# Column-restricted copies in the block-doubling triangular inverse of layer 0 (ScalarE evacuation of the below-block product, VectorE predicated merge)

A Trainium2 kernel in raw Bass, reviewed for correctness before it was run.

## The reference

~~~python
import math
import functools
import jax
import jax.numpy as jnp
from jax import lax
import numpy as np
D_MODEL = 1024
BATCH = 1
SEQ = 512
DEPTH = 2
HEAD_DIM = 64
D_FF = 4 * D_MODEL
RMS_EPS = 1e-6
RWKV_HEADS = 8
RWKV_WIDTH = RWKV_HEADS * HEAD_DIM
RWKV_DECAY_LORA = 64
RWKV_A_LORA = 64
RWKV_GATE_LORA = 128
RWKV_GN_EPS = 6.4e-4
RWKV_SIZES = (RWKV_WIDTH, RWKV_WIDTH, RWKV_WIDTH, RWKV_DECAY_LORA, RWKV_A_LORA, RWKV_GATE_LORA)
RWKV_COLS = sum(RWKV_SIZES)
GDN_HEADS = 8
GDN_WIDTH = GDN_HEADS * HEAD_DIM
GDN_CONV = 4
GDN_CHUNK = 64
GDN_SIZES = (3 * GDN_WIDTH, GDN_HEADS, GDN_HEADS, GDN_WIDTH)
GDN_COLS = sum(GDN_SIZES)
EVEN_COLS = RWKV_COLS + GDN_COLS
EVEN_MIX_WIDTH = RWKV_WIDTH + GDN_WIDTH
DSA_HEADS = 8
DSA_KV_HEADS = 2
DSA_GROUP = DSA_HEADS // DSA_KV_HEADS
DSA_WIDTH = DSA_HEADS * HEAD_DIM
IDX_HEADS = 8
IDX_DIM = 64
DSA_TOPK_MAX = 256
DSA_Q_BLOCK = 128
MOBA_HEADS = 8
MOBA_WIDTH = MOBA_HEADS * HEAD_DIM
MOBA_BLOCK = 256
MOBA_TOPK = 3
MOBA_Q_BLOCK = 32
ODD_SIZES = (DSA_WIDTH, 2 * DSA_KV_HEADS * HEAD_DIM, IDX_HEADS * IDX_DIM, IDX_DIM, IDX_HEADS, MOBA_WIDTH, MOBA_WIDTH, MOBA_WIDTH)
ODD_COLS = sum(ODD_SIZES)
ODD_MIX_WIDTH = DSA_WIDTH + MOBA_WIDTH
ALIBI_HEADS = DSA_HEADS + MOBA_HEADS
kernel_name = 'hybrid_rwkv7_gdn_dsa_moba_trunk'
def split_cols(p, sizes):
    offs = np.cumsum((0,) + tuple(sizes))
    return [p[..., int(offs[i]):int(offs[i + 1])] for i in range(len(sizes))]
def rms_norm(x, g, eps=RMS_EPS):
    xf = x.astype(jnp.float32)
    y = xf * lax.rsqrt(jnp.mean(xf * xf, axis=-1, keepdims=True) + eps)
    return (y * g.astype(jnp.float32)).astype(x.dtype)
def layer_norm(x, w, b, eps=1e-6):
    xf = x.astype(jnp.float32)
    xc = xf - jnp.mean(xf, axis=-1, keepdims=True)
    y = xc * lax.rsqrt(jnp.mean(xc * xc, axis=-1, keepdims=True) + eps)
    return (y * w.astype(jnp.float32) + b.astype(jnp.float32)).astype(x.dtype)
def l2_normalize(x, eps=1e-6):
    xf = x.astype(jnp.float32)
    return (xf * lax.rsqrt(jnp.sum(xf * xf, axis=-1, keepdims=True) + eps)).astype(x.dtype)
def token_shift(x):
    return jnp.pad(x, ((0, 0), (1, 0), (0, 0)))[:, :-1]
def causal_depthwise_conv(x, w):
    K, C = w.shape
    return lax.conv_general_dilated(x, w[:, None, :].astype(x.dtype), window_strides=(1,), padding=[(K - 1, 0)], dimension_numbers=('NWC', 'WIO', 'NWC'), feature_group_count=C)
def alibi_slopes(n):
    return 2.0 ** (-8.0 * jnp.arange(1, n + 1, dtype=jnp.float32) / n)
def rwkv7_scan(r, log_w, k, v, a, b):
    B, T, H, N = r.shape
    def step(S, inp):
        r_t, w_t, k_t, v_t, a_t, b_t = inp
        sa = jnp.einsum('bhvk,bhk->bhv', S, a_t)
        S = S * w_t[:, :, None, :] + sa[..., None] * b_t[:, :, None, :] + v_t[..., None] * k_t[:, :, None, :]
        return S, jnp.einsum('bhvk,bhk->bhv', S, r_t)
    xs = tuple(jnp.moveaxis(t.astype(jnp.float32), 1, 0) for t in (r, jnp.exp(log_w), k, v, a, b))
    S0 = jnp.zeros((B, H, N, N), jnp.float32)
    _, o = lax.scan(step, S0, xs)
    return jnp.moveaxis(o, 0, 1)
def rwkv7_mix(p, mu, w0, w2, a0, a2, g2, k_k, k_a, r_k, lnx_w, lnx_b):
    B, T, _ = p.shape
    H, N = RWKV_HEADS, HEAD_DIM
    f32 = jnp.float32
    p = p + (token_shift(p) - p) * mu
    r, k, v, wd, ad, gd = split_cols(p, RWKV_SIZES)
    w_pre = (w0 + jnp.tanh(wd) @ w2).astype(f32)
    log_decay = -jnp.exp(-jax.nn.softplus(-w_pre) - 0.5)
    a = jax.nn.sigmoid(a0 + ad @ a2)
    g = jax.nn.sigmoid(gd) @ g2
    kk = l2_normalize((k * k_k).reshape(B, T, H, N))
    k = k * (1.0 + (a - 1.0) * k_a)
    def heads(t):
        return t.reshape(B, T, H, N)
    r_h, k_h, v_h, a_h = heads(r), heads(k), heads(v), heads(a)
    o = rwkv7_scan(r_h, heads(log_decay), k_h, v_h, -kk, kk * a_h)
    oc = o - jnp.mean(o, axis=-1, keepdims=True)
    o = oc * lax.rsqrt(jnp.mean(oc * oc, axis=-1, keepdims=True) + RWKV_GN_EPS)
    o = o.reshape(B, T, RWKV_WIDTH) * lnx_w.astype(f32) + lnx_b.astype(f32)
    bonus = jnp.sum((r_h * k_h * r_k).astype(f32), axis=-1, keepdims=True) * v_h.astype(f32)
    o = o + bonus.reshape(B, T, RWKV_WIDTH)
    return (o * g.astype(f32)).astype(p.dtype)
def chunk_gated_delta_rule(q, k, v, g, beta):
    B, T, H, N = q.shape
    C = GDN_CHUNK
    f32 = jnp.float32
    pad = (-T) % C
    def chunks(t):
        t = jnp.pad(t.astype(f32), [(0, 0), (0, pad)] + [(0, 0)] * (t.ndim - 2))
        t = jnp.moveaxis(t, 2, 1)
        return t.reshape((B, H, -1, C) + t.shape[3:])
    q = chunks(q) * (N ** -0.5)
    k, v = chunks(k), chunks(v)
    g = jnp.cumsum(chunks(g), axis=-1)
    beta = chunks(beta)
    causal = jnp.tril(jnp.ones((C, C), dtype=bool))
    strict = jnp.tril(jnp.ones((C, C), dtype=bool), -1)
    decay = jnp.exp(jnp.where(causal, g[..., :, None] - g[..., None, :], -jnp.inf))
    k_beta = k * beta[..., None]
    a_mat = jnp.where(strict, jnp.einsum('bhnik,bhnjk->bhnij', k_beta, k) * decay, 0.0) + jnp.eye(C, dtype=f32)
    tri = functools.partial(lax.linalg.triangular_solve, left_side=True, lower=True, unit_diagonal=True)
    u = tri(a_mat, v * beta[..., None])
    w = tri(a_mat, k_beta * jnp.exp(g)[..., None])
    qk = jnp.where(causal, jnp.einsum('bhnik,bhnjk->bhnij', q, k) * decay, 0.0)
    def step(S, inp):
        q_c, k_c, u_c, w_c, g_c, qk_c = inp
        v_new = u_c - jnp.einsum('bhck,bhkv->bhcv', w_c, S)
        o_c = jnp.einsum('bhck,bhkv->bhcv', q_c * jnp.exp(g_c)[..., None], S) + jnp.einsum('bhij,bhjv->bhiv', qk_c, v_new)
        g_last = g_c[..., -1:]
        S = S * jnp.exp(g_last)[..., None] + jnp.einsum('bhck,bhcv->bhkv', k_c * jnp.exp(g_last - g_c)[..., None], v_new)
        return S, o_c
    xs = tuple(jnp.moveaxis(t, 2, 0) for t in (q, k, u, w, g, qk))
    S0 = jnp.zeros((B, H, N, v.shape[-1]), f32)
    _, o = lax.scan(step, S0, xs)
    o = jnp.moveaxis(o, 0, 2).reshape(B, H, -1, N)[:, :, :T]
    return jnp.moveaxis(o, 1, 2)
def gated_deltanet_mix(p, conv_w, a_log, dt_bias, norm_w):
    B, T, _ = p.shape
    H, N = GDN_HEADS, HEAD_DIM
    f32 = jnp.float32
    qkv, b_in, a_in, z = split_cols(p, GDN_SIZES)
    qkv = jax.nn.silu(causal_depthwise_conv(qkv, conv_w))
    q, k, v = (t.reshape(B, T, H, N) for t in split_cols(qkv, (GDN_WIDTH, GDN_WIDTH, GDN_WIDTH)))
    q, k = l2_normalize(q), l2_normalize(k)
    beta = jax.nn.sigmoid(b_in.astype(f32))
    g = -jnp.exp(a_log.astype(f32)) * jax.nn.softplus(a_in.astype(f32) + dt_bias.astype(f32))
    o = chunk_gated_delta_rule(q, k, v, g, beta)
    o = rms_norm(o, norm_w) * jax.nn.silu(z.astype(f32)).reshape(B, T, H, N)
    return o.reshape(B, T, GDN_WIDTH).astype(p.dtype)
def dsa_attention(q, kv, iq, ik, iw, q_norm, k_norm, ln_w, ln_b, slopes):
    B, T, _ = q.shape
    H, KV, G, N = DSA_HEADS, DSA_KV_HEADS, DSA_GROUP, HEAD_DIM
    f32 = jnp.float32
    top_k = min(DSA_TOPK_MAX, T // 4)
    QB = DSA_Q_BLOCK if T % DSA_Q_BLOCK == 0 else T
    n_qb = T // QB
    q = rms_norm(q.reshape(B, T, H, N), q_norm)
    k_in, v_in = split_cols(kv, (KV * N, KV * N))
    k = rms_norm(k_in.reshape(B, T, KV, N), k_norm)
    v = v_in.reshape(B, T, KV, N)
    iq = iq.reshape(B, T, IDX_HEADS, IDX_DIM)
    ik = layer_norm(ik, ln_w, ln_b)
    iw = iw.astype(f32) * IDX_HEADS ** -0.5
    s_pos = jnp.arange(T)
    b_idx = jnp.arange(B)[:, None, None]
    m = slopes.reshape(KV, G)[None, None, :, :, None]
    def one_block(args):
        q_b, iq_b, iw_b, start = args
        t_pos = start + jnp.arange(QB)
        logits = jnp.einsum('bqhd,bsd->bqhs', iq_b, ik).astype(f32) * IDX_DIM ** -0.5
        score = jnp.einsum('bqh,bqhs->bqs', iw_b, jax.nn.relu(logits))
        score = jnp.where(s_pos[None, None, :] <= t_pos[None, :, None], score, -jnp.inf)
        _, idx = lax.top_k(score, top_k)
        k_sel = k[b_idx, idx]
        v_sel = v[b_idx, idx]
        dist = (t_pos[None, :, None] - idx).astype(f32)
        sc = jnp.einsum('bqgrn,bqsgn->bqgrs', q_b.reshape(B, QB, KV, G, N), k_sel).astype(f32) * N ** -0.5
        sc = sc - m * dist[:, :, None, None, :]
        sc = jnp.where((dist >= 0)[:, :, None, None, :], sc, -jnp.inf)
        pr = jax.nn.softmax(sc, axis=-1).astype(v.dtype)
        o = jnp.einsum('bqgrs,bqsgn->bqgrn', pr, v_sel)
        return o.reshape(B, QB, DSA_WIDTH)
    def blocks(t):
        return jnp.moveaxis(t.reshape((B, n_qb, QB) + t.shape[2:]), 1, 0)
    o = lax.map(one_block, (blocks(q), blocks(iq), blocks(iw), jnp.arange(n_qb) * QB))
    return jnp.moveaxis(o, 0, 1).reshape(B, T, DSA_WIDTH)
def moba_attention(q, k, v, q_norm, k_norm, slopes):
    B, T, _ = q.shape
    H, N, BS, QB = MOBA_HEADS, HEAD_DIM, MOBA_BLOCK, MOBA_Q_BLOCK
    f32 = jnp.float32
    n_kb = -(-T // BS)
    t_pad = n_kb * BS
    n_sel = min(MOBA_TOPK, n_kb - 1)
    pad = ((0, 0), (0, t_pad - T), (0, 0), (0, 0))
    q = jnp.pad(rms_norm(q.reshape(B, T, H, N), q_norm), pad)
    k = jnp.pad(rms_norm(k.reshape(B, T, H, N), k_norm), pad)
    v = jnp.pad(v.reshape(B, T, H, N), pad)
    k_bh = jnp.transpose(k.reshape(B, n_kb, BS, H, N), (0, 3, 1, 2, 4))
    v_bh = jnp.transpose(v.reshape(B, n_kb, BS, H, N), (0, 3, 1, 2, 4))
    k_mean = jnp.mean(k_bh.astype(f32), axis=3)
    scale = N ** -0.5
    b_idx = jnp.arange(B)[:, None, None, None]
    h_idx = jnp.arange(H)[None, None, :, None]
    def one_block(args):
        q_b, start = args
        t_pos = start + jnp.arange(QB)
        own = start // BS
        k_own = lax.dynamic_slice_in_dim(k, own * BS, BS, axis=1)
        v_own = lax.dynamic_slice_in_dim(v, own * BS, BS, axis=1)
        dist = (t_pos[:, None] - (own * BS + jnp.arange(BS))[None, :]).astype(f32)
        sc = jnp.einsum('bqhn,bshn->bqhs', q_b, k_own).astype(f32) * scale - slopes[None, None, :, None] * dist[None, :, None, :]
        sc = jnp.where((dist >= 0)[None, :, None, :], sc, -jnp.inf)
        if n_sel == 0:
            pr = jax.nn.softmax(sc, axis=-1).astype(v.dtype)
            return jnp.einsum('bqhs,bshn->bqhn', pr, v_own)
        gate = jnp.einsum('bqhn,bhjn->bqhj', q_b.astype(f32), k_mean)
        gate = jnp.where(jnp.arange(n_kb) < own, gate, -jnp.inf)
        _, sel = lax.top_k(gate, n_sel)
        k_sel = k_bh[b_idx, h_idx, sel]
        v_sel = v_bh[b_idx, h_idx, sel]
        sel_pos = sel[..., None] * BS + jnp.arange(BS)
        dist_sel = (t_pos[None, :, None, None, None] - sel_pos).astype(f32)
        sc_sel = jnp.einsum('bqhn,bqhjsn->bqhjs', q_b, k_sel).astype(f32) * scale - slopes[None, None, :, None, None] * dist_sel
        sc_sel = jnp.where((sel < own)[..., None], sc_sel, -jnp.inf)
        sc_all = jnp.concatenate([sc, sc_sel.reshape(B, QB, H, n_sel * BS)], axis=-1)
        pr = jax.nn.softmax(sc_all, axis=-1).astype(v.dtype)
        o = jnp.einsum('bqhs,bshn->bqhn', pr[..., :BS], v_own)
        o = o + jnp.einsum('bqhjs,bqhjsn->bqhn', pr[..., BS:].reshape(B, QB, H, n_sel, BS), v_sel)
        return o
    n_qb = t_pad // QB
    q_blocks = jnp.moveaxis(q.reshape(B, n_qb, QB, H, N), 1, 0)
    o = lax.map(one_block, (q_blocks, jnp.arange(n_qb) * QB))
    return jnp.moveaxis(o, 0, 1).reshape(B, t_pad, MOBA_WIDTH)[:, :T]
def even_mixer(h, w_in, w_out, mu, w0, w2, a0, a2, g2, k_k, k_a, r_k, lnx_w, lnx_b, conv_w, a_log, dt_bias, gdn_norm_w):
    p = h @ w_in
    o_a = rwkv7_mix(p[..., :RWKV_COLS], mu, w0, w2, a0, a2, g2, k_k, k_a, r_k, lnx_w, lnx_b)
    o_b = gated_deltanet_mix(p[..., RWKV_COLS:], conv_w, a_log, dt_bias, gdn_norm_w)
    return jnp.concatenate([o_a, o_b], axis=-1) @ w_out
def odd_mixer(h, w_in, w_out, dsa_q_norm, dsa_k_norm, idx_k_ln_w, idx_k_ln_b, moba_q_norm, moba_k_norm):
    p = h @ w_in
    dq, dkv, iq, ik, iw, mq, mk, mv = split_cols(p, ODD_SIZES)
    slopes = alibi_slopes(ALIBI_HEADS)
    o_c = dsa_attention(dq, dkv, iq, ik, iw, dsa_q_norm, dsa_k_norm, idx_k_ln_w, idx_k_ln_b, slopes[0::2])
    o_d = moba_attention(mq, mk, mv, moba_q_norm, moba_k_norm, slopes[1::2])
    return jnp.concatenate([o_c, o_d], axis=-1) @ w_out
def relu2_mlp(h, w1, w2):
    return jnp.square(jax.nn.relu(h @ w1)) @ w2
def setup_inputs(seed: int = 0) -> dict:
    key = jax.random.key(seed)
    keys = iter(jax.random.split(key, 64))
    f32 = jnp.float32
    def normal(shape, scale):
        return jax.random.normal(next(keys), shape, f32) * scale
    def uniform(shape, lo, hi):
        return jax.random.uniform(next(keys), shape, f32, lo, hi)
    ne = (DEPTH + 1) // 2
    no = DEPTH // 2
    dt = jnp.exp(uniform((ne, GDN_HEADS), math.log(1e-3), math.log(1e-1)))
    return {
        'x': normal((BATCH, SEQ, D_MODEL), 1.0),
        'norm1_g': 1.0 + normal((DEPTH, D_MODEL), 0.05),
        'norm2_g': 1.0 + normal((DEPTH, D_MODEL), 0.05),
        'mlp_w1': normal((DEPTH, D_MODEL, D_FF), D_MODEL ** -0.5),
        'mlp_w2': normal((DEPTH, D_FF, D_MODEL), D_FF ** -0.5),
        'ev_w_in': normal((ne, D_MODEL, EVEN_COLS), D_MODEL ** -0.5),
        'ev_w_out': normal((ne, EVEN_MIX_WIDTH, D_MODEL), EVEN_MIX_WIDTH ** -0.5),
        'rwkv_mu': uniform((ne, RWKV_COLS), 0.0, 1.0),
        'rwkv_w0': uniform((ne, RWKV_WIDTH), -6.5, -1.5),
        'rwkv_w2': normal((ne, RWKV_DECAY_LORA, RWKV_WIDTH), 0.5 * RWKV_DECAY_LORA ** -0.5),
        'rwkv_a0': normal((ne, RWKV_WIDTH), 0.1),
        'rwkv_a2': normal((ne, RWKV_A_LORA, RWKV_WIDTH), 0.5 * RWKV_A_LORA ** -0.5),
        'rwkv_g2': normal((ne, RWKV_GATE_LORA, RWKV_WIDTH), RWKV_GATE_LORA ** -0.5),
        'rwkv_k_k': 0.85 + normal((ne, RWKV_WIDTH), 0.05),
        'rwkv_k_a': 1.0 + normal((ne, RWKV_WIDTH), 0.05),
        'rwkv_r_k': normal((ne, RWKV_HEADS, HEAD_DIM), 0.1),
        'rwkv_lnx_w': 1.0 + normal((ne, RWKV_WIDTH), 0.05),
        'rwkv_lnx_b': normal((ne, RWKV_WIDTH), 0.02),
        'gdn_conv_w': normal((ne, GDN_CONV, 3 * GDN_WIDTH), GDN_CONV ** -0.5),
        'gdn_a_log': jnp.log(uniform((ne, GDN_HEADS), 1.0, 16.0)),
        'gdn_dt_bias': dt + jnp.log(-jnp.expm1(-dt)),
        'gdn_norm_w': 1.0 + normal((ne, HEAD_DIM), 0.05),
        'od_w_in': normal((no, D_MODEL, ODD_COLS), D_MODEL ** -0.5),
        'od_w_out': normal((no, ODD_MIX_WIDTH, D_MODEL), ODD_MIX_WIDTH ** -0.5),
        'dsa_q_norm': 1.0 + normal((no, HEAD_DIM), 0.05),
        'dsa_k_norm': 1.0 + normal((no, HEAD_DIM), 0.05),
        'idx_k_ln_w': 1.0 + normal((no, IDX_DIM), 0.05),
        'idx_k_ln_b': normal((no, IDX_DIM), 0.02),
        'moba_q_norm': 1.0 + normal((no, HEAD_DIM), 0.05),
        'moba_k_norm': 1.0 + normal((no, HEAD_DIM), 0.05),
    }
def reference(x, norm1_g, norm2_g, mlp_w1, mlp_w2, ev_w_in, ev_w_out, rwkv_mu, rwkv_w0, rwkv_w2, rwkv_a0, rwkv_a2, rwkv_g2, rwkv_k_k, rwkv_k_a, rwkv_r_k, rwkv_lnx_w, rwkv_lnx_b, gdn_conv_w, gdn_a_log, gdn_dt_bias, gdn_norm_w, od_w_in, od_w_out, dsa_q_norm, dsa_k_norm, idx_k_ln_w, idx_k_ln_b, moba_q_norm, moba_k_norm):
    for i in range(DEPTH):
        j = i // 2
        h = rms_norm(x, norm1_g[i])
        if i % 2 == 0:
            mix = even_mixer(h, ev_w_in[j], ev_w_out[j], rwkv_mu[j], rwkv_w0[j], rwkv_w2[j], rwkv_a0[j], rwkv_a2[j], rwkv_g2[j], rwkv_k_k[j], rwkv_k_a[j], rwkv_r_k[j], rwkv_lnx_w[j], rwkv_lnx_b[j], gdn_conv_w[j], gdn_a_log[j], gdn_dt_bias[j], gdn_norm_w[j])
        else:
            mix = odd_mixer(h, od_w_in[j], od_w_out[j], dsa_q_norm[j], dsa_k_norm[j], idx_k_ln_w[j], idx_k_ln_b[j], moba_q_norm[j], moba_k_norm[j])
        x = x + mix.astype(x.dtype)
        x = x + relu2_mlp(rms_norm(x, norm2_g[i]), mlp_w1[i], mlp_w2[i]).astype(x.dtype)
    return x
_drawn_inputs = setup_inputs
def setup_inputs(seed=0):
    import zlib
    import numpy as np
    out = dict(_drawn_inputs(seed))
    spreads = {}
    factors = {'rwkv_lnx_b': 2.85,
     'dsa_q_norm': 8.0,
     'dsa_k_norm': 8.0,
     'idx_k_ln_b': 2.931,
     'moba_q_norm': 8.0,
     'moba_k_norm': 8.0}
    for name, (base, spread) in spreads.items():
        noise = np.random.default_rng([zlib.crc32(name.encode()), seed]).standard_normal(out[name].shape)
        drawn = base * np.exp(spread * noise) if base else spread * noise
        out[name] = jnp.asarray(drawn.astype(out[name].dtype))
    for name, factor in factors.items():
        out[name] = (out[name] * factor).astype(out[name].dtype)
    return out
~~~

## The kernel before

This version passed the check below.

Parts that the change does not touch are left out, as marked.

~~~python
from contextlib import ExitStack, contextmanager
import numpy as np
import concourse.bass as bass
from concourse import mybir
F32 = mybir.dt.float32
F32R = mybir.dt.float32r
I32 = mybir.dt.int32
ALU = mybir.AluOpType
ACT = mybir.ActivationFunctionType
AX = mybir.AxisListType
P = 128
SEQ = 512
D = 1024
DFF = 4096
HD = 64
KT = D // P
TT = SEQ // P
W = SEQ
NH = 8
PAIRS = NH // 2
PW = 516
CH = HD
NC = SEQ // CH
CW = CH + 1
UW = 256
USLOT = UW + NH
LEVELS = 6
RMS_EPS = 1e-6
GN_EPS = 6.4e-4
RWKV_COLS = 1792
GDN_QKV = RWKV_COLS
GDN_BA = RWKV_COLS + 3 * 512
GDN_Z = GDN_BA + 2 * NH
OD_K, OD_V, OD_IQ, OD_IK, OD_IW = 512, 640, 768, 1280, 1344
OD_MQ = 1352
OD_MV = OD_MQ + 1024
TOPK = min(256, SEQ // 4)
CAUSAL_FILL = -3.0e38
TAKEN = -3.4e38
FAR = 1.0e30
# ... lines 41 to 64 left out
def trunk_kernel(nc, a, out):
    ctx = ExitStack()
    with ctx:
        def sem(name):
            return ctx.enter_context(nc.semaphore(name))
        ARENA, PARTS = 53000, 28224
        X_HI, PW_HI, X_LO = 6696, 12968, 46760
        with nc.sbuf_tensor("below_x_hi", [P, X_HI], F32), nc.sbuf_tensor("x_hi", [P, KT, W], F32R) as PH, \
                nc.sbuf_tensor("below_pw", [P, PW_HI - X_HI - KT * W], F32), \
                nc.sbuf_tensor("pw_hi", [P, 3, KT, P], F32R) as PWH, nc.sbuf_tensor("pw_lo", [P, 3, KT, P], F32R) as PWL:
            pass
        lower = ctx.enter_context(nc.sbuf_tensor("lower", [P, PARTS], F32))
        with nc.sbuf_tensor("below_x_lo", [P, X_LO - PARTS], F32), nc.sbuf_tensor("x_lo", [P, KT, W], F32R) as PL:
            pass
        with nc.sbuf_tensor("upper", [P, ARENA - PARTS], F32) as upper:
            pass
        def parts(name, a_, n, w):
            return ctx.enter_context(nc.sbuf_tensor(name, [P, a_, n, w], F32R))
        AH, AL, HL, HH = (parts(n_, 1, KT, W)[:, 0] for n_ in ("a_hi", "a_lo", "h_lo", "h_hi"))
        WHB, WLB = (ctx.enter_context(nc.sbuf_tensor(n_, [P, 2, KT * USLOT], F32R)) for n_ in ("w_hi", "w_lo"))
        ps = ctx.enter_context(nc.psum_tensor("ps", [P, 8, 512], F32))
# ... lines 86 to 101 left out
        XT = grid(carve(KT * W), KT, W)
        o_const = carve(4 * P)
        CONST = flat(o_const, 4 * P)
        IDENT, ONES, HEADS2, INCL = (flat(o_const + i * P, P) for i in range(4))
        o_merge = carve(LEVELS * P)
        MERGE = grid(o_merge, LEVELS, HD)
        INCLC, STRICTC, EYEC, NINCLC = (flat(o_merge + (LEVELS + i) * HD, HD) for i in range(4))
        SCANM = flat(carve(NC * CW), NC * CW)
        PC = flat(carve(P), P)
# ... lines 111 to 120 left out
        OMKA, OMMU = small(4), small(14)
        ALOG, DTB, NEA = small(NH), small(NH), small(NH)
        AB = by_chunk(16)
        BETA, GLOG, GTMP, GCUM = by_chunk(NH), by_chunk(NH), by_chunk(NH), by_chunk(NH)
        NBETA = GTMP
        EG = by_chunk(NH)
        EREST = by_chunk(NH)
        ESTATE = small(PAIRS * NC).rearrange("p (j c) -> p j c", j=PAIRS)
        FSTATE = small(PAIRS * NC).rearrange("p (j c) -> p j c", j=PAIRS)
        NMEAN, VAR, RSTD, UNUSED = small(NH), small(16), small(16), small(4)
        SPARE_EXP = small(4)
        QSCALE, QW = small(2 * PAIRS), small(2 * PAIRS)
        IW = by_chunk(NH)
        SSQ = small(TT)
        M8 = small(8 * (TT - 1)).rearrange("p (i n) -> p i n", i=TT - 1)
        NMX, RSUM, RINV = small(2 * NH), small(2 * NH), small(2 * NH)
# ... lines 137 to 144 left out
        RKV, GQKV = grid(o_rkv, 12, W), grid(o_gqkv, 12, W)
        R, K, V = (grid(o_rkv + i * 4 * W, 4, W) for i in range(3))
        GQ, GK, GV = (grid(o_gqkv + i * 4 * W, 4, W) for i in range(3))
        Z, KK, B, G, BON = (grid(o, 4, W) for o in (o_z, o_kk, o_b, o_g, o_bon))
        CUM = flat(o_cum, 4 * NC * CW).rearrange("p (c k t) -> p c k t", c=4, k=NC)
        tail = top[0]
        XIN = grid(o_gqkv, TT, D)
        PR, PR2 = flat(o_z, P), flat(o_z + P, P)
        SQ = [None] + [grid(o_ring + 4 * W, KT, W)] * 3
        SQ_KKS = flat(carve(4 * PW), 4 * W)
        carve(56)
        o_pl = carve(KT * W)
        PRAW = flat(o_ring, 2 * KT * P).rearrange("p (s k n) -> p s k n", s=2, k=KT)
        assert (X_HI, PW_HI, X_LO) == (o_ht, o_ring + 2 * KT * P, o_pl)
        LW2, G2, WA, GD = flat(o_lw2, W), flat(carve(W), W), flat(carve(W), W), flat(carve(W), W)
        RS = [flat(carve(W), W)] + [flat(o_ring + 12 * W, W)] * 3
        WAB = SQ_KKS[:, 0:KT * 32].rearrange("p (k n) -> p k n", k=KT)
        FOLD = RSTD
        JUNK, DIAG, ABF = flat(o_g, D), flat(o_bon, W), flat(o_gqkv + 8 * W, W)
        SQ_KK, SQ_GQ = [SQ_KKS[:, c * W:(c + 1) * W] for c in range(4)], [Z[:, c, :] for c in range(4)]
        SQ_GK = [WA, GD, G2, LW2]
        HALVES = (slice(0, HD), slice(HD, P))
        WSLOT = KT * USLOT
# ... lines 168 to 172 left out
        def home(where, n=4 * P):
# ... lines 174 to 178 left out
            raise AssertionError(where)
        def by_head(x):
            return x.rearrange("p (j q t) -> p j q t", j=PAIRS, q=2)
        def of_tokens(x, s):
            return x[:, :, s * P:(s + 1) * P].rearrange("p j (q t) -> p j q t", q=2)
        LTR, LTG, TIR, TIG, XMR, XMG, DT = (by_head(home("inverse")) for _ in range(7))
        GTRI = by_head(home("even"))
        VR, VG, KGT, KTOK, BTOK, QIR, QIG = ([by_head(home("even")), by_head(home("odd"))] for _ in range(7))
        EUP, EDN = (home("last", 2 * PAIRS * CW).rearrange("p (j q t) -> p j q t", j=PAIRS, q=2) for _ in range(2))
        X1R, UN, VN, OR, OSQ, OSQG = (by_head(home("odd")) for _ in range(6))
        OG = by_head(home("last"))
        RQ = home("odd", 2 * 512).rearrange("p (q n) -> p q n", q=2)
        RSS, QSS = (RQ[:, :, i * 256:i * 256 + 256].rearrange("p q (j v) -> p j q v", j=PAIRS) for i in range(2))
        SR, SG = (home("odd", PAIRS * HD).rearrange("p (j v) -> p j v", j=PAIRS) for _ in range(2))
        MK = DT
        QC_KC, AD_RD = flat(o_gqkv, 8 * W), flat(o_kk, 8 * W)
        RBM, GRK, RK, MKV = ([of_tokens(x, s) for s in range(TT)] for x in (V, GV, B, K))
        RAW = flat(o_ht, 2 * KT * USLOT).rearrange("p (s k n) -> p s k n", s=2, k=KT)
        SQT = grid(o_ring, 4, W)
        L1 = grid(o_ring, 21, W)
        o_vall = o_ring + 21 * W
        VALL = grid(o_vall, TT, 1024)
        o_score = o_vall + 4096
        SCORE = grid(o_score, 3, W)
        DIST = flat(o_merge, W)
        o_bias = PARTS
        BIASW = P * TT * (TT + 1) // 2
        BIAS = grid(o_bias, 2, BIASW)
        o_att = o_bias + 2 * BIASW
        SQ1, SQK = [grid(o_att, 4, W), grid(o_att + 4 * W, 4, W)], grid(o_att + 9 * W, 2, W)
        RT = grid(o_att, 4, W)
        o_wh1, o_wl1 = PARTS + 4 * KT * W, PARTS + 4 * KT * W + 2 * KT * USLOT
        PT = [[grid(o_att, TT, W), grid(o_att + TT * W, TT, W)], [grid(o_wh1, TT, W), grid(o_wl1, TT, W)]]
        assert o_att + (2 * TT + 3) * W <= PARTS + 2 * KT * W
        ZB = [grid(o, 2, W) for o in (o_att + 2 * TT * W, o_ring + 16 * W, o_ring + 18 * W, o_score,
                                      o_score + 2 * W)]
        assert o_score + 4 * W <= PARTS
        NZ = len(ZB)
        PV = [L1[:, 20, :], flat(o_att + (2 * TT + 2) * W, W)]
        RB = DIST
        RSW = [flat(o_score + 4 * W + i * P, P) for i in range(3)]
        assert o_score + 4 * W + 3 * P <= PARTS
        OUTT = grid(work, TT, D)
        at = dict(norm1=0, norm2=16, mu=32, w0=46, a0=50, k_k=54, k_a=58, r_k=62, lnx_w=66,
                  lnx_b=70, conv=74)
        NPC = 122
        GDNN, DQN, DKN, LNW, LNB, MQN, MKN = range(7)
# ... lines 226 to 241 left out
        PQ = len(readers)
# ... lines 243 to 260 left out
        VIW = P + NH
# ... lines 262 to 279 left out
        (e_diff, e_dn, e_up, e_ra, e_kb, e_gtri, e_dsub, e_dt, r_kt, r_vr, r_vg, r_btok, r_ktok,
         r_kk, r_lt, r_rbm, r_kd, r_mkv, r_x1, r_ks, r_u, r_y, r_rs, e_state, e_og, e_oc,
         e_sqg, e_sqr, e_var, e_ln, e_rstd, e_on, r_tr, r_tg) = (sem(n) for n in (
             "e_diff e_dn e_up e_ra e_kb e_gtri e_dsub e_dt r_kt r_vr r_vg r_btok r_ktok "
             "r_kk r_lt r_rbm r_kd r_mkv r_x1 r_ks r_u r_y r_rs e_state e_og e_oc "
             "e_sqg e_sqr e_var e_ln e_rstd e_on r_tr r_tg").split())
        (inv_eye, inv_q0, inv_x, inv_xm, inv_y, inv_t, inv_q, inv_done, r_rk, masked) = (sem(n) for n in (
            "inv_eye inv_q0 inv_x inv_xm inv_y inv_t inv_q inv_done r_rk masked").split())
        LAST = LEVELS - 1
        (n_sq, n_rs, n_used, ik_centred, dist_ready, idx_acc, idx_masked, half_filled, cols_added, half_ln,
# ... lines 290 to 294 left out
        STEPS = 2 * PAIRS * TT
        LAG = 2
        VALUES, SUMS = 7, 6
        def slope(b, p):
            return float(np.float32(2.0) ** np.float32(-0.5 * (2 * (b % PAIRS * 2 + p) + b // PAIRS + 1)))
        MIXED = (4, 5, 6, 7, 0, 1, 2, 3)
        LAST_OR, SPARE = 2, (2, 0)
# ... lines 302 to 333 left out
        def _(sp):
            def rows(dst, vec):
                sp.dma_start(dst, vec).then_inc(dma_par, 16)
            def parameters():
# ... lines 338 to 346 left out
                for i, name in enumerate(PAR64):
                    rows(PR2[i:i + 1, :].rearrange("p (h d) -> p h d", h=2),
                         a[name].unsqueeze(1).broadcast_to([1, 2, HD]))
                for dst, vec in ((ALOG, a["gdn_a_log"].broadcast_to([P, NH])),
                                 (DTB, a["gdn_dt_bias"].broadcast_to([P, NH])),
                                 (LW2[0:HD, :], a["rwkv_w2"][0]), (LW2[HD:P, :], a["rwkv_a2"][0]),
                                 (G2, a["rwkv_g2"][0])):
# ... lines 354 to 417 left out
        def _(pe):
# ... lines 419 to 436 left out
            def products(o, pairs, waits=None):
# ... lines 438 to 444 left out
                for i_, (k, wh, wl, xh, xl) in enumerate(pairs):
                    if waits is not None:
                        waits[0](k)
                    pe.matmul(o, wh, xh, start=(i_ == 0), stop=False)
                    pe.matmul(o, wl, xh, start=False, stop=False)
                for i_, (k, wh, wl, xh, xl) in enumerate(pairs):
                    if waits is not None:
                        waits[1](k)
                    mm = pe.matmul(o, wh, xl, start=False, stop=(i_ == n_ - 1))
# ... lines 454 to 624 left out
            def key_values(s):
# ... lines 626 to 629 left out
                both_halves(2, MK, VR[s % 2], True).then_inc(f_mkv, 1)
            def below_blocks(s, lev):
                n = 2 * LAST * s + 2 * lev
                for g, (lt, ti) in enumerate(((LTR, TIR), (LTG, TIG))):
                    pe.wait_ge(inv_t, n + (2 if lev == 0 else g + 1))
                    both_halves(g, lt, ti, True).then_inc(inv_x, 1)
            def joined_blocks(s, lev):
                n = 2 * LAST * s + 2 * lev
                for g, (qi, xm) in enumerate(((QIR, XMR), (QIG, XMG))):
                    pe.wait_ge(inv_xm, n + g + 1)
                    if lev == 0:
                        pe.wait_ge(inv_q0, 2 * s + 2)
                    else:
                        pe.wait_ge(inv_q, 2 * (LAST - 1) * s + 2 * (lev - 1) + g + 1)
                    if lev < LAST - 1:
                        both_halves(g, qi[s % 2], xm, True).then_inc(inv_y, 1)
                    else:
                        both_halves(g, xm, qi[s % 2], True).then_inc(inv_y, 1)
            def state_reads(s, k):
                c = 2 * s + k
# ... lines 650 to 717 left out
            for s in range(TT):
# ... lines 719 to 738 left out
                if behind:
                    state_sums(m, 1)
                    chunk_out(m)
                for lev in range(1, LAST - 1):
                    below_blocks(s, lev)
                    joined_blocks(s, lev)
                below_blocks(s, LAST - 1)
                if s == TT - 1:
# ... lines 747 to 787 left out
            def half_tile(o, half, wh, wl, xh, xl, waits=None, between=None):
                x_cols = columns_of(half)
                for k in range(KT):
                    if waits is not None:
                        pe.wait_ge(h_hi, waits + k + 1)
                    pe.matmul(o[:, x_cols], wh[:, k, :], xh[:, k, x_cols], start=(k == 0), stop=False)
                    pe.matmul(o[:, x_cols], wl[:, k, :], xh[:, k, x_cols], start=False, stop=False)
                if between is not None:
                    between()
                for k in range(KT):
                    if waits is not None:
                        pe.wait_ge(h_lo, waits + k + 1)
                    mm = pe.matmul(o[:, x_cols], wh[:, k, :], xl[:, k, x_cols], start=False, stop=(k == KT - 1))
# ... lines 801 to 1019 left out
        def _(act):
# ... lines 1021 to 1042 left out
            def weight_hi(u, dyn=0, q_done=None, dyn_q=0):
                act.wait_ge(raw_full[u % 2], dyn + raw_count(u))
                if q_done is not None:
                    filled(q_done, dyn_q)
                w = unit_cols(u)
# ... lines 1048 to 1118 left out
            for x in range(len(tiles)):
# ... lines 1120 to 1150 left out
                if x == 15:
# ... lines 1152 to 1159 left out
                    act.activation(FSTATE, FSTATE, ACT.Exp).then_inc(l0_act, 1)
                if 16 <= x <= 27 and x not in (19, 23, 26):
                    silu0({16: 0, 17: 1, 18: 2, 20: 4, 21: 5, 22: 6, 24: 8, 25: 9, 27: 10}[x])
                if x == 19:
                    silu0(3)
                    act.wait_ge(conv_used, 4)
                    squares0(GQ, SQ_GQ)
                    inverse_norm("kk", SQ_KK)
                if x == 22:
                    inverse_norm("gq", SQ_GQ)
                if x == 23:
                    silu0(7)
                    act.wait_ge(conv_used, 8)
                    squares0(GK, SQ_GK)
                if x == 26:
                    inverse_norm("gk", SQ_GK)
                if x == 27:
                    silu0(11)
            def decays(s):
                act.wait_ge(e_diff, s + 1)
                if s > 0:
                    act.wait_ge(e_kb, s)
                act.activation(EDN, EUP, ACT.Exp, scale=-1.0).then_inc(e_dn, 1)
                act.wait_ge(e_dn, s + 1)
                act.activation(EUP, EUP, ACT.Exp).then_inc(e_up, 1)
            def flat4(x):
                return x.rearrange("p j q t -> p (j q t)")
            def row_exp(s):
                act.wait_ge(e_dsub, s + 1)
                act.activation(flat4(DT), flat4(DT), ACT.Exp).then_inc(e_dt, 1)
                if s > 1:
                    turned_out(s - 2)
            def token_rows(s):
                if s == 0:
                    row_exp(s)
                act.wait_ge(f_vr, s + 1)
                act.activation(flat4(VR[s % 2]), bank[0], ACT.Copy).then_inc(r_vr, 1)
                act.wait_ge(f_vg, s + 1)
                act.activation(flat4(VG[s % 2]), bank[1], ACT.Copy).then_inc(r_vg, 1)
                if s > 0:
                    row_exp(s)
                act.wait_ge(f_btok, s + 1)
                act.activation(flat4(BTOK[s % 2]), bank[2], ACT.Copy).then_inc(r_btok, 1)
                act.wait_ge(f_ktok, s + 1)
                act.activation(flat4(KTOK[s % 2]), bank[3], ACT.Copy).then_inc(r_ktok, 1)
            def product_of(b, w):
                return ps[:, b:b + 2, :].rearrange("p q (j w t) -> p j q w t", j=PAIRS, w=2)[:, :, :, w, :]
            def lower_rows(s):
                act.wait_ge(f_bd, s + 1)
                act.activation(LTR, product_of(2, 0), ACT.Copy, scale=-1.0).then_inc(r_lt, 1)
                act.activation(RBM[s], product_of(2, 1), ACT.Copy).then_inc(r_rbm, 1)
            def key_values(s):
                act.wait_ge(r_kd, s + 1)
                act.activation(RK[s], product_of(0, 1), ACT.Copy).then_inc(r_rk, 1)
                act.wait_ge(f_mkv, s + 1)
                act.activation(MKV[s], by_head(bank[2]), ACT.Copy).then_inc(r_mkv, 1)
            def solved(s, k):
                c, part = 2 * s + k, HALVES[k]
                act.wait_ge(f_qs, c + 1)
                act.activation(RQ[part, :, :], ps[HALVES[1 - k], 4:6, :], ACT.Copy).then_inc(r_rs, 1)
                act.wait_ge(f_u, c + 1)
                act.activation(flat4(UN)[part, :], ps[part, 6, :], ACT.Copy, scale=-1.0).then_inc(r_u, 1)
                act.wait_ge(f_y, c + 1)
                act.activation(flat4(VN)[part, :], ps[part, 7, :], ACT.Copy).then_inc(r_y, 1)
            def below_blocks(s, lev):
                for g, xm in enumerate((XMR, XMG)):
                    act.wait_ge(inv_x, 2 * LAST * s + 2 * lev + g + 1)
                    act.activation(flat4(xm), bank[g], ACT.Copy).then_inc(inv_xm, 1)
            def out_squares(s):
                act.wait_ge(e_og, s + 1)
                act.activation(OSQG, by_head(bank[7]), ACT.Square).then_inc(e_sqg, 1)
                act.wait_ge(e_oc, s + 1)
                act.activation(OSQ, by_head(bank[6]), ACT.Square).then_inc(e_sqr, 1)
            def out_rms(s):
                act.wait_ge(e_var, 2 * s + 1)
                act.activation(RSTD[:, 0:NH], VAR[:, 0:NH], ACT.Ln, bias=GN_EPS, scale=1.0 / HD).then_inc(e_ln, 1)
                act.wait_ge(e_var, 2 * s + 2)
                act.activation(RSTD[:, NH:2 * NH], VAR[:, NH:2 * NH], ACT.Ln, bias=RMS_EPS, scale=1.0 / HD)\
                   .then_inc(e_ln, 1)
                act.wait_ge(e_ln, 2 * s + 2)
                act.activation(RSTD, RSTD, ACT.Exp, scale=-0.5).then_inc(e_rstd, 1)
            def turned_out(s):
                rows = slice(s * P, (s + 1) * P)
                act.wait_ge(f_tr, s + 1)
                for j in range(4):
                    last = act.activation(R[:, j, rows], bank[6][:, j * P:(j + 1) * P], ACT.Identity,
                                          bias=pc("lnx_b", j), scale=pc("lnx_w", j))
                last.then_inc(r_tr, 1)
                act.wait_ge(f_tg, s + 1)
                act.activation(GQ[:, :, rows], bank[7].rearrange("p (j t) -> p j t", j=4),
                               ACT.Copy, scale=pc2(GDNN)).then_inc(r_tg, 1)
            def last_out_of_state(k):
                c, part = 2 * TT - 2 + k, HALVES[k]
                act.wait_ge(f_qs, c + 1)
                act.activation(RQ[part, :, :], ps[part, SPARE[k]:SPARE[k] + 2, :], ACT.Copy).then_inc(r_rs, 1)
            def last_solved(k):
                c, part = 2 * TT - 2 + k, HALVES[k]
                act.wait_ge(f_u, c + 1)
                act.activation(flat4(UN)[part, :], ps[part, 6, :], ACT.Copy, scale=-1.0).then_inc(r_u, 1)
                if k == 1:
                    act.wait_ge(f_qs, c + 1)
                    act.activation(RQ[part, :, 0:256], ps[part, SPARE[k]:SPARE[k] + 2, 0:256], ACT.Copy).then_inc(r_rss, 1)
                act.wait_ge(f_y, c + 1)
                act.activation(flat4(VN)[part, :], ps[part, 7, :], ACT.Copy).then_inc(r_y, 1)
                if k == 1:
                    act.activation(RQ[part, :, 256:512], ps[part, SPARE[k]:SPARE[k] + 2, 256:512], ACT.Copy).then_inc(r_rs, 1)
            def last_squares():
                act.wait_ge(e_oc, TT)
                act.activation(OSQ, by_head(bank[LAST_OR]), ACT.Square).then_inc(e_sqr, 1)
                act.wait_ge(e_og, TT)
                act.activation(OSQG, by_head(bank[7]), ACT.Square).then_inc(e_sqg, 1)
            decays(0)
            for c in range(4):
                act.wait_ge(p_read[0], p_reads(pq["Z"] + c))
                act.activation(Z[:, c, :], Z[:, c, :], ACT.Silu).then_inc(conv_used, 1)
            act.activation(SPARE_EXP, ONES[:, 0:4], ACT.Exp)
            for s in range(TT):
                m, behind = s - 1, s > 0
                token_rows(s)
                if behind:
                    solved(m, 0)
                lower_rows(s)
                key_values(s)
                if behind:
                    solved(m, 1)
                if s < TT - 1:
                    decays(s + 1)
                below_blocks(s, 0)
                below_blocks(s, 1)
                below_blocks(s, 2)
# ... lines 1290 to 1356 left out
            def value_rows(v):
                filled(q_v[v])
                for i in range(2):
                    vin = src(q_v[v])[:, i * VIW:i * VIW + P].rearrange("p (g d) -> p g d", g=2)
                    act.activation(VALL[:, 2 * v + i, 0:512].rearrange("p (g r d) -> p g r d", g=2, r=4),
                                   vin.unsqueeze(2).broadcast_to([P, 2, 4, HD]), ACT.Copy)
                act.activation(IW[:, 2 * v:2 * v + 2, :],
                               src(q_v[v])[:, 0:2 * VIW].rearrange("p (i c) -> p i c", i=2)[:, :, P:VIW],
# ... lines 1365 to 1486 left out
        def _(dve):
# ... lines 1488 to 1551 left out
            dve.wait_ge(dma_late, 16 * 5)
            dve.tensor_tensor(GTMP, AB[:, :, NH:2 * NH], DTB.unsqueeze(1).broadcast_to([P, TT, NH]),
                              add).then_inc(gate_in, 1)
            dve.memset(CUM[:, :, :, 0:1].rearrange("p c k o -> p (c k) o"), 0.0)
# ... lines 1556 to 1566 left out
            dve.scalar_tensor_tensor(out=GLOG, in0=GTMP, scalar=-1.0,
                                     in1=NEA.unsqueeze(1).broadcast_to([P, TT, NH]),
                                     op0=mul, op1=mul).then_inc(glog_ready, 1)
            for c in range(4):
# ... lines 1571 to 1594 left out
            dve.tensor_tensor(wide(EREST), o[:, 32:64], wide(GCUM), sub).then_inc(gcum_ready, 1)
            t.link(dve.tensor_tensor(FSTATE.unsqueeze(3), CUM[:, :, :, CH:CW], CUM[:, :, :, CH // 2:CH // 2 + 1], sub))
            dve.tensor_tensor(FSTATE[:, :, 0:NC - 1].unsqueeze(3), FSTATE[:, :, 0:NC - 1].unsqueeze(3),
                              CUM[:, :, 1:NC, CH // 2:CH // 2 + 1], add).then_inc(gcum_ready, 1)
            for c in range(4):
# ... lines 1600 to 1636 left out
                cols = columns_of(half)
                for k in ks:
                    dve.wait_ge(h_hi, split_to(2) + half * KT + k + 1)
                    dve.tensor_tensor(HL[:, k, cols], SQ[2][:, k, cols], as_f32(HH[:, k, cols]), sub).then_inc(h_lo, 1)
            def mask(m):
                return m.unsqueeze(1).unsqueeze(1).broadcast_to([P, PAIRS, 2, HD])
            def per_head(x, s, n=HD, part=slice(0, P)):
                y = x[part, s, :].rearrange("p (j q) -> p j q", q=2)
                return y.unsqueeze(3).broadcast_to([part.stop - part.start, PAIRS, 2, n])
            def per_state(x, c):
                return x[:, :, c:c + 1].broadcast_to([P, PAIRS, HD])
            def product_of(b, w):
                return ps[:, b:b + 2, :].rearrange("p q (j w t) -> p j q w t", j=PAIRS, w=2)[:, :, :, w, :]
            def state_read(part, col):
                return ps[part, 4:6, col:col + 4 * HD].rearrange("p q (j v) -> p j q v", j=PAIRS)
            def decay_steps(s):
                mid = CUM[:, :, 2 * s:2 * s + 2, CH // 2:CH // 2 + 1].broadcast_to([P, PAIRS, 2, CW])
                if s > 0:
                    dve.wait_ge(e_ra, s)
                    dve.wait_ge(e_dn, s)
                dve.tensor_tensor(EUP, CUM[:, :, 2 * s:2 * s + 2, :], mid, sub).then_inc(e_diff, 1)
            def scaled_rows(s):
                r, kk = of_tokens(R, s), of_tokens(KK, s)
                dve.wait_ge(e_up, s + 1)
                dve.tensor_tensor(r, r, EUP[:, :, :, 1:CW], mul)
                dve.tensor_tensor(kk, kk, EUP[:, :, :, 0:CH], mul).then_inc(e_ra, 1)
            def row_decays(s):
                dve.wait_ge(f_grow, s + 1)
                t.link(dve.tensor_tensor(DT, by_head(bank[2]), per_head(GCUM, s), sub))
                dve.tensor_scalar(DT, DT, 0.0, None, ALU.min).then_inc(e_dsub, 1)
                dve.wait_ge(f_kt, s + 1)
                dve.tensor_tensor(KGT[s % 2], by_head(bank[3]), per_head(EREST, s), mul).then_inc(r_kt, 1)
            def gated_products(s):
                dve.wait_ge(e_dt, s + 1)
                t.link(dve.tensor_tensor(LTG, DT, per_head(NBETA, s), mul))
                dve.wait_ge(f_vg, s + 1)
                dve.wait_ge(f_kk, s + 1)
                dve.tensor_tensor(GRK[s], product_of(0, 0), LTG, mul)
                dve.tensor_tensor(LTG, product_of(0, 1), LTG, mul).then_inc(r_kk, 1)
                dve.wait_ge(r_kk, s + 1)
                dve.wait_ge(inv_eye, 2 * s + 1)
                dve.copy_predicated(QIG[s % 2], blocks(MERGE[:, 0, :]), LTG).then_inc(inv_q0, 1)
            def lower_products(s):
                dve.wait_ge(r_lt, s + 1)
                dve.wait_ge(inv_eye, 2 * s + 2)
                dve.copy_predicated(QIR[s % 2], blocks(MERGE[:, 0, :]), LTR).then_inc(inv_q0, 1)
            def key_products(s):
                dve.wait_ge(f_kd, s + 1)
                dve.tensor_tensor(MK, product_of(0, 0), mask(STRICTC), mul).then_inc(r_kd, 1)
            def blocks(m):
                return m.bitcast(I32).unsqueeze(1).unsqueeze(1).broadcast_to([P, PAIRS, 2, HD])
            def flat4(x):
                return x.rearrange("p j q t -> p (j q t)")
            def first_inverse(s):
                for g, (ti, qi) in enumerate(((TIG, QIG), (TIR, QIR))):
                    dve.wait_ge(inv_q0, 2 * s + g + 1)
                    dve.transpose(flat4(ti), flat4(qi[s % 2])).then_inc(inv_t, 1)
            def joined_blocks(s, lev):
                n = 2 * LAST * s + 2 * lev
                inner = lev < LAST - 1
                for g, x in enumerate((TIR, TIG) if inner else (QIR[s % 2], QIG[s % 2])):
                    dve.wait_ge(inv_y, n + g + 1)
                    dve.copy_predicated(x, blocks(MERGE[:, lev + 1, :]), by_head(bank[g]))\
                       .then_inc(inv_t if inner else inv_done, 1)
                if inner:
                    for g, (ti, qi) in enumerate(((TIR, QIR), (TIG, QIG))):
                        dve.wait_ge(inv_t, n + 2 + g + 1)
                        dve.transpose(flat4(qi[s % 2]), flat4(ti)).then_inc(inv_q, 1)
            def state_reads(s, k):
                c, part = 2 * s + k, HALVES[k]
                dve.wait_ge(f_ks, c + 1)
                dve.wait_ge(r_mkv, s + 1)
                dve.tensor_tensor(X1R[part], state_read(part, 0), MKV[s][part], add).then_inc(r_x1, 1)
                reads = state_read(part, 4 * HD)
                t.link(dve.tensor_tensor(reads, reads, per_head(EG, s, part=part), mul))
                dve.tensor_tensor(VG[s % 2][part], VG[s % 2][part], reads, sub).then_inc(r_ks, 1)
            def solved(s, k):
                c, part = 2 * s + k, HALVES[k]
                dve.wait_ge(f_qs, c + 1)
                t.link(dve.tensor_tensor(SG, SG, per_state(ESTATE, c), mul))
            def state_sums(s, k):
                c = 2 * s + k
                dve.wait_ge(f_sr, c + 1)
                t.link(dve.tensor_tensor(SR, SR, ps[:, 4, 0:4 * HD].rearrange("p (j v) -> p j v", j=PAIRS), add))
                dve.tensor_tensor(SR, SR, per_state(FSTATE, c), mul)
                dve.wait_ge(f_sg, c + 1)
                dve.tensor_tensor(SG, SG, ps[:, 5, 0:4 * HD].rearrange("p (j v) -> p j v", j=PAIRS), add)\
                   .then_inc(e_state, 1)
            def heads(x):
                return x.rearrange("p j q v -> p (j q) v")
            def per_row(x):
                return x.unsqueeze(2).broadcast_to([P, NH, HD])
            def centred(o):
                t.link(dve.tensor_reduce(NMEAN, o.rearrange("p (h v) -> p h v", h=NH), AX.X, add, negate=True))
                o = o.rearrange("p (h v) -> p h v", h=NH)
                dve.scalar_tensor_tensor(out=o, in0=per_row(NMEAN), scalar=1.0 / HD, in1=o, op0=mul, op1=add)\
                   .then_inc(e_oc, 1)
            def decayed_reads(s):
                dve.wait_ge(r_rs, 2 * s + 2)
                t.link(dve.tensor_tensor(QSS, QSS, per_head(EG, s), mul))
            def chunk_out(s):
                dve.wait_ge(f_og, s + 1)
                dve.wait_ge(f_or, s + 1)
                t.link(dve.tensor_tensor(by_head(bank[6]), by_head(bank[6]), RSS, add))
                dve.tensor_tensor(by_head(bank[7]), by_head(bank[7]), QSS, add).then_inc(e_og, 1)
            def last_out():
                o = by_head(bank[LAST_OR])
                dve.wait_ge(f_or, TT)
                dve.wait_ge(r_rs, 2 * TT - 1)
                dve.wait_ge(r_rss, 1)
                t.link(dve.tensor_tensor(o, o, RSS, add))
                centred(bank[LAST_OR])
                dve.wait_ge(f_og, TT)
                dve.wait_ge(r_qs, 1)
                dve.tensor_tensor(by_head(bank[7]), by_head(bank[7]), QSS, add).then_inc(e_og, 1)
            def out_var(s):
                for x, sq, at in ((0, OSQ, e_sqr), (1, OSQG, e_sqg)):
                    dve.wait_ge(at, s + 1)
                    dve.tensor_reduce(VAR[:, x * NH:(x + 1) * NH], heads(sq), AX.X, add).then_inc(e_var, 1)
            def out_scaled(s):
                dve.wait_ge(e_rstd, s + 1)
                last = s == TT - 1
                made = ((OR, bank[LAST_OR if last else 6], 0), (OG, bank[7], NH))
                for o, b, at in (reversed(made) if last else made):
                    dve.tensor_tensor(heads(o), b.rearrange("p (h v) -> p h v", h=NH), per_row(RSTD[:, at:at + NH]), mul)\
                       .then_inc(e_on, 1)
# ... lines 1763 to 1928 left out
            IK = L1[:, 20, :]
# ... lines 1930 to 2041 left out
        def _(pool):
            t = Tally(pool, pool_step)
            mul = ALU.mult
            FULL = grid(o_kk, LEVELS, P)
# ... lines 2046 to 2072 left out
            pool.tensor_tensor(WAB[:, :, 0:16], PRAW[:, 0, :, 0:16],
                               PC[:, 0:KT].unsqueeze(2).broadcast_to([P, KT, 16]), mul).then_inc(pw_lo, 1)
            tile_lo(3)
            select(INCL, 0, [[1, P]], -1, 0.0)
# ... lines 2077 to 2082 left out
            select(first, 0, [[-2, P // 2]], 1, 0.0, ALU.is_equal)
            for lev in range(1, LEVELS):
                if lev == 3:
                    tile_lo(4)
                b = 1 << lev
                last = int(lev == LEVELS - 1)
                low = FULL[:, lev, :].rearrange("p (n q w) -> p n q w", q=2, w=b)[:, :, last, :]
                t.link(pool.memset(low, 1.0))
                select(low, 0 if last else -b, [[-2 * b, P // (2 * b)], [0, b]], 1, 0.0)
# ... lines 2092 to 2100 left out
            for part in HALVES:
                t.link(pool.tensor_copy(MERGE[part], FULL[part, :, part]))
                t.link(pool.tensor_copy(INCLC[part], INCL[part, part]))
                t.link(pool.tensor_copy(EYEC[part], IDENT[part, part]))
# ... lines 2105 to 2107 left out
            def of_heads(x):
                return x.unsqueeze(1).unsqueeze(1).broadcast_to([P, PAIRS, 2, HD])
            def gate_rows(s):
                if s > 0:
                    pool.wait_ge(f_grow, s)
                g = GLOG[:, s, :].rearrange("p (j q) -> p j q", q=2).unsqueeze(3).broadcast_to([P, PAIRS, 2, HD])
                pool.tensor_tensor(GTRI, of_heads(INCLC), g, mul).then_inc(e_gtri, 1)
            def scaled_rows(s):
# ... lines 2116 to 2128 left out
            def masks(s):
                for x, made, m in ((GRK, r_kk, NINCLC), (RBM, r_rbm, INCLC), (RK, r_rk, INCLC)):
                    pool.wait_ge(made, s + 1)
                    pool.tensor_tensor(x[s], x[s], of_heads(m), mul).then_inc(masked, 1)
            pool.wait_ge(l0_dve, 1)
# ... lines 2134 to 2136 left out
            for s in range(TT):
# ... lines 2138 to 2145 left out
                else:
# ... lines 2147 to 2151 left out
                    pool.wait_ge(r_rs, 2 * TT)
                    pool.tensor_tensor(QSS, QSS, EG[:, s, :].rearrange("p (j q) -> p j q", q=2).unsqueeze(3)
                                       .broadcast_to([P, PAIRS, 2, HD]), ALU.mult).then_inc(r_qs, 1)
            def weight_lo(u, dyn=0):
                pool.wait_ge(hi_ready, dyn + (u + 1))
# ... lines 2157 to 2169 left out
            pool.tensor_tensor(packed_in(AL), RAW[:, u % 2, :, 0:UW], as_f32(packed_in(AH)), ALU.subtract)\
                .then_inc(lo_ready, 1)
            t.link(pool.iota(DIST.bitcast(I32), [[-1, W]], base=W - P, channel_multiplier=1))
            t.link(pool.tensor_copy(DIST, DIST.bitcast(I32)))
            pool.affine_select(out=DIST, in_=DIST, pattern=[[-1, W]], compare_op=ALU.is_ge, fill=FAR,
                               base=W - P, channel_multiplier=1).then_inc(dist_ready, 1)
# ... lines 2176 to 2189 left out
            def wide_sums(n):
# ... lines 2191 to 2194 left out
                pool.tensor_copy(RSW[n % 3].rearrange("p (q v) -> p q v", q=2),
                                 RINV[:, col:col + 2].unsqueeze(2).broadcast_to([P, 2, HD])).then_inc(at_rw, 1)
            def mixed_lo(b):
                pool.wait_ge(mix_hi, KT + b + 1)
# ... lines 2199 to 2209 left out
N_PAR = 2 + 8 + 1 + len(PAR64)
_INS = ("x norm1_g norm2_g mlp_w1 mlp_w2 ev_w_in ev_w_out rwkv_mu rwkv_w0 rwkv_w2 rwkv_a0 rwkv_a2 "
# ... lines 2212 to 2214 left out
def kernel(**inputs):
# ... lines 2216 to 2219 left out
    for name in _INS:
        x = np.ascontiguousarray(inputs[name])
        arrays[f"in_{name}_dram"] = x
        aps[name] = nc.dram_tensor(f"in_{name}_dram", x.shape, mybir.dt.from_np(x.dtype),
                                   kind="ExternalInput").ap()
    out = nc.dram_tensor("out_0_dram", (1, SEQ, D), F32, kind="ExternalOutput").ap()
# ... lines 2226 to 2229 left out
~~~

## The change

The layer-0 mixers invert unit triangular 64x64 matrices by doubling the solved block size, and each level merges only one off-diagonal block per pair. The change makes ScalarE copy only the even column blocks of the first product into XMR and XMG. VectorE's predicated merge runs only over the column blocks where the level's MERGE mask can be nonzero. Both instructions then process half the elements, with the matmuls and the semaphores left as they were.

~~~diff
--- before.py
+++ after.py
@@ -1220,12 +1220,14 @@
                 act.wait_ge(f_u, c + 1)
                 act.activation(flat4(UN)[part, :], ps[part, 6, :], ACT.Copy, scale=-1.0).then_inc(r_u, 1)
                 act.wait_ge(f_y, c + 1)
                 act.activation(flat4(VN)[part, :], ps[part, 7, :], ACT.Copy).then_inc(r_y, 1)
+            def every_other(x, lev):
+                return x.rearrange("p (n u b) -> p n u b", u=2, b=2 << lev)[:, :, 0, :]
             def below_blocks(s, lev):
                 for g, xm in enumerate((XMR, XMG)):
                     act.wait_ge(inv_x, 2 * LAST * s + 2 * lev + g + 1)
-                    act.activation(flat4(xm), bank[g], ACT.Copy).then_inc(inv_xm, 1)
+                    act.activation(every_other(flat4(xm), lev), every_other(bank[g], lev), ACT.Copy).then_inc(inv_xm, 1)
             def out_squares(s):
                 act.wait_ge(e_og, s + 1)
                 act.activation(OSQG, by_head(bank[7]), ACT.Square).then_inc(e_sqg, 1)
                 act.wait_ge(e_oc, s + 1)
@@ -1695,9 +1697,13 @@
                 n = 2 * LAST * s + 2 * lev
                 inner = lev < LAST - 1
                 for g, x in enumerate((TIR, TIG) if inner else (QIR[s % 2], QIG[s % 2])):
                     dve.wait_ge(inv_y, n + g + 1)
-                    dve.copy_predicated(x, blocks(MERGE[:, lev + 1, :]), by_head(bank[g]))\
+                    u, b = int(not inner), 2 << lev
+                    new, made = (y.rearrange("p (h n u b) -> p h n u b", h=NH, u=2, b=b)[:, :, :, u, :]
+                                 for y in (flat4(x), bank[g]))
+                    m = MERGE[:, lev + 1, :].rearrange("p (n u b) -> p n u b", u=2, b=b)[:, :, u, :]
+                    dve.copy_predicated(new, m.bitcast(I32).unsqueeze(1).broadcast_to([P, NH, HD // (2 * b), b]), made)\
                        .then_inc(inv_t if inner else inv_done, 1)
                 if inner:
                     for g, (ti, qi) in enumerate(((TIR, QIR), (TIG, QIG))):
                         dve.wait_ge(inv_t, n + 2 + g + 1)
~~~

## The check

The check is the build for the chip, then a run in the instruction-level simulator with its race detector on. The run must end, and the outputs must be finite and agree with the reference within bounds. The ways it can end:

A. it passes
B. a data race: two accesses to the same memory (SBUF, PSUM or DRAM) that nothing orders, a PSUM bank conflict among them
C. a semaphore race: a wait that different increments can meet, or an increment or clear that is not ordered with a wait and can change what the wait sees
D. deadlock or hang: instructions wait on each other for ever, whether the build finds the cycle, the simulator stops, or the run times out
E. NaN or inf turns up in an output or on the way
F. wrong values: finite, but they differ from the reference by more than the check allows
G. a read of memory that was never written or still holds another tile's data, or an access out of bounds
H. the build refuses the kernel: no space, an operand or instruction that the hardware rules do not allow, or a check of the builder such as low-precision accumulation
I. the chip stops the program with an error

## The review, before the run

**Which columns are needed.** At inner levels PE runs `both_halves(g, qi[s % 2], xm, True)`, so column n of the result depends only on column n of `xm`. The merge uses `MERGE[:, lev + 1, :]`. Its ones sit in blocks of width `b = 1 << lev` at index `last` of each pair, that is, even blocks of width `2 << lev` in terms of the caller's `lev`. `every_other` keeps even blocks of the same width, and the merge takes `u = 0`. These agree.

At `lev = 4` the operands swap to `both_halves(g, xm, qi[s % 2], True)`, so columns of `xm` become rows of the result. `MERGE[:, 5, :]` has `last = 1`, so its columns are 32..63 and `u = int(not inner) = 1` matches. Its rows must be 0..31 of each half, or the earlier version would have overwritten solved diagonal blocks. Those rows come from `xm` columns 0..31, which are exactly the ones copied. Columns outside `u` had a zero mask before, so skipping them changes nothing.

**Stale columns of XM (least trust).** PE presumably still reads all 64 columns per head. Copied columns at lev 0 are 0,1,4,5,…; at lev 1, 0..3, 8..11,…; at lev 4, 0..31. Columns 62 and 63 of each head are never written by this copy.
- Garbage there reaches only result columns with `u = 1` at inner levels, which are not read. At `lev = 4` it reaches only rows 32..63, which VectorE reads but the mask drops. Contraction runs over partitions, and every copied column is written on all 128, so garbage never mixes into a kept sum.
- The remaining danger is never-written memory, which would be NaN in the first trip. The definition of `home("inverse")` is hidden. The visible carves put `o_ht` at 6696, `o_ring` at 10920 and `o_pl` at 46760, and they nearly fill the 53000-word arena. Space dead by this phase is mainly `x_hi`, `x_lo`, the raw and split projection weights, and the square buffers. All of these hold finite layer-0 data by then. Seven tiles of 512 are 3584 words, which would fit in either 4096-word x half. That is strong evidence, not proof.

**Ordering of those stale bytes.** The old full-width ScalarE write already had to follow every earlier access to the region. The new one keeps the same waits, and PE follows through `pe.wait_ge(inv_xm, n + g + 1)`. Columns left from earlier levels were covered by earlier `inv_xm` waits in the same PE stream.

**Partial writes of TI and QI.** Per tile `inv_t` gets 2 from `first_inverse` and 2 from each of four inner levels, so 10 = `2 * LAST`, which matches `n`. PE waits for each of them. `inv_q` gets 8 per tile, and PE waits for `8s + 7` and `8s + 8` at lev 4 before its products. Consumers of QI therefore have both the transpose and the final merge ordered. `inv_x`, `inv_xm`, `inv_y` and `inv_done` keep their counts.

**PSUM.** Banks 0 and 1 pass from PE to ScalarE to PE to VectorE with the same waits. Narrower reads add no concurrent access, so the bank collision described in the Trainium skill's "PSUM — Partial Sum Buffer" page does not arise.

**Shapes.** On ScalarE, `512/(2b)` is 128, 64, 32, 16, 8, and pairs never cross a head because `2b <= 64`. On VectorE, `new`, `made` and the mask are all `[P, 8, 64/(2b), b]`, from `[P, 8, 16, 2]` to `[P, 8, 1, 32]`. The mask has three free dimensions with steps 0, 2b, 1. `product_of` already gives `tensor_tensor` three unmergeable free dimensions. The bitcast keeps the element size, the data stays 4 bytes wide, and only `made` is in PSUM.

**Python scope.** `flat4` is defined in both engine functions, and the generator is consumed at once with `u` and `b` bound.

**Numerics.** Kept elements have the same operands and the same operations, so values are unchanged.

Chances: A 86%, B 2%, C 1%, D 1%, E 4%, F 2%, G 2%, H 2%, I 0%.

Forecast: A.

## The result

The version read memory that it had not written, or went out of bounds.

~~~text
RuntimeError: Attempt to read data for sbuf tensor lower (id: 11) accessed memory that's potentially conflicting with
  - x_hi (line 72, 
~~~

## The repair

A later version passed the same check. Against the failing version:

~~~diff
--- before.py
+++ after.py
@@ -1220,19 +1220,23 @@
                 act.wait_ge(f_u, c + 1)
                 act.activation(flat4(UN)[part, :], ps[part, 6, :], ACT.Copy, scale=-1.0).then_inc(r_u, 1)
                 act.wait_ge(f_y, c + 1)
                 act.activation(flat4(VN)[part, :], ps[part, 7, :], ACT.Copy).then_inc(r_y, 1)
             def every_other(x, lev):
                 return x.rearrange("p (n u b) -> p n u b", u=2, b=2 << lev)[:, :, 0, :]
             def below_blocks(s, lev):
                 for g, xm in enumerate((XMR, XMG)):
                     act.wait_ge(inv_x, 2 * LAST * s + 2 * lev + g + 1)
-                    act.activation(every_other(flat4(xm), lev), every_other(bank[g], lev), ACT.Copy).then_inc(inv_xm, 1)
+                    if s == lev == 0:
+                        act.activation(flat4(xm), bank[g], ACT.Copy).then_inc(inv_xm, 1)
+                    else:
+                        act.activation(every_other(flat4(xm), lev), every_other(bank[g], lev), ACT.Copy)\
+                           .then_inc(inv_xm, 1)
             def out_squares(s):
                 act.wait_ge(e_og, s + 1)
                 act.activation(OSQG, by_head(bank[7]), ACT.Square).then_inc(e_sqg, 1)
                 act.wait_ge(e_oc, s + 1)
                 act.activation(OSQ, by_head(bank[6]), ACT.Square).then_inc(e_sqr, 1)
             def out_rms(s):
                 act.wait_ge(e_var, 2 * s + 1)
                 act.activation(RSTD[:, 0:NH], VAR[:, 0:NH], ACT.Ln, bias=GN_EPS, scale=1.0 / HD).then_inc(e_ln, 1)
                 act.wait_ge(e_var, 2 * s + 2)
~~~

## Why

**The fault.** The ScalarE copy `act.activation(every_other(flat4(xm), lev), every_other(bank[g], lev), ACT.Copy)` no longer fills `XMR` and `XMG`. PE still takes them whole as a matmul operand: `both_halves(g, qi[s % 2], xm, True)`. The body of `both_halves` is left out, but the change did not narrow it.

Count the first trip, `s = 0`, `lev = 0`.
- `n = 2 * LAST * s + 2 * lev` is 0.
- Blocks are `2 << 0` = 2 columns wide, and every second one is copied. In each head, columns 0, 1, 4, 5, … 60, 61 are written and columns 2, 3, 6, 7, … 62, 63 are not. That is 256 of 512 columns per tile.
- PE waits for `inv_xm` to reach 1 and then reads `XMR`. The wait is met. The copy it waits for simply covered half the tile, and no earlier level had filled the rest.

**Why the tool names two tensors.** `x_hi` is declared as its own SBUF tensor at word 6696 (`X_HI`) and spans `KT * W` = 4096 words, to 10792. Its `with` block closes at once. `lower` is then opened over words 0 to 28224 (`PARTS`), so the two names cover the same bytes. `XMR` and `XMG` are views of the arena, placed by `home("inverse")`. The message reports a read through `lower` that meets bytes still belonging to `x_hi`. The old full-width copy rewrote every byte of the tile through the arena before PE read it. The new copy left the odd blocks with their earlier owner, and the checker refused the read.

The gap also does not close later in the failing version. Level 1 writes 0..3, 8..11, … 56..59, and level 4 writes 0..31. Columns 62 and 63 of each head are written at no level.

**The repair.** The branch `if s == lev == 0:` restores `act.activation(flat4(xm), bank[g], ACT.Copy)` for both tiles, once each. After it every column of `XMR` and `XMG` has been written through the arena. Every later half-width copy leaves old product columns behind, which may be read. The `else` branch is the failing line, only rewrapped. The VectorE half of the change, with its `new`, `made` and `m` views, stays as it was in the version that passes, so it had no part in the failure.

**Cure or silence.** For the rule the checker enforces, it is a cure: the bytes are owned before they are read. It probably does not alter any kept value. At inner levels, column n of the product depends only on column n of `xm`, and the merge reads only the even blocks. At level 4, columns 32..63 of `xm` become result rows that the mask should drop. The repaired version reads stale columns at its later levels and passes, so stale finite columns there do no harm. That stale `x_hi` data in the first trip would be as harmless follows from the same reasoning, but was not run.

**Not settled.** The message is cut off, so it does not show the instruction or the rest of its list. The first shown reader of the unwritten columns is PE's product at `s = 0`, `lev = 0`, and a repair confined to that trip fits it. The exact address of each tile is in lines left out.

## On a chip

Probably only the checker objects: the leftover bytes should be finite layer-0 values, and by the code they reach only result columns or rows that the merge does not keep. This rests on the kernel's code, with the body of `both_halves` unseen, and was not run.

## The review in hindsight

The review found the right place and named it as least trusted: columns of `xm` that the copy skips and PE still reads, down to columns 62 and 63. It then closed the doubt with the wrong test.

The step that failed is "The remaining danger is never-written memory, which would be NaN in the first trip", answered by "All of these hold finite layer-0 data by then." That assumes any finite leftover may be read. A matmul's read of bytes that still belong to another tensor is refused whatever their value, so the finding that the tiles "would fit in either 4096-word x half" was evidence for failure, not for safety.

The printed code shows the aliasing. `x_hi` is a separate `nc.sbuf_tensor` at `X_HI`, and `lower` is opened across the same words. The ordering paragraph asked when the old bytes were last touched, not through which tensor they were written. Its remark on "Columns left from earlier levels" is true of later levels, but at `s = 0`, `lev = 0` there is no earlier level.

The column arithmetic, the counts and the VectorE shapes were right. The repair keeps the VectorE half unchanged. G was given 2%.

## What to carry to other kernels

When a write is narrowed to the part that matters, list every reader of the buffer and check that each is narrowed too, or that the rest was written earlier through the same tensor. Work this out for the very first trip, where no earlier iteration has filled the gap. In an arena that overlays several named tensors, finite leftovers are not enough: the simulator refuses a matmul's read of bytes that another tensor still owns. Here one full-width write on the first trip was enough for the check. In another kernel, also check that no other tensor takes the bytes between trips, and that the stale values cannot reach a kept result.
